# A change to a kernel

A Trainium2 kernel in raw Bass. Each change is traced through the code before it is run; then its result is given, and at the end why.

## The inputs

From the reference program:

~~~python
D_MODEL = 1024
BATCH = 1
SEQ = 512
DEPTH = 1
DEC_BATCH = 8
DEC_SEQ = 4
PAST_LEN = 4096
PAGE_SIZE = 128
D_RNN = D_MODEL
N_LRU_BLOCKS = 16
LRU_BLOCK = D_RNN // N_LRU_BLOCKS
LRU_CONV_W = 4
LRU_C = 8.0
D_CONV = D_MODEL
CONF_CONV_W = 31
N_EXPERTS = 16
N_GROUPS = 4
EXPERTS_PER_GROUP = N_EXPERTS // N_GROUPS
TOP_K = 2
D_EXPERT = D_MODEL // 2
N_IN = 2 * D_RNN + 2 * D_CONV + 2 * D_MODEL
SPLITS = [D_RNN, 2 * D_RNN, 2 * D_RNN + D_CONV, 2 * D_RNN + 2 * D_CONV, 2 * D_RNN + 2 * D_CONV + D_MODEL]
RMS_EPS = 1e-6
LN_EPS = 1e-5
kernel_name = 'hawk_conformer_moe_adaln_step'
~~~

The reference program's inputs, by name, type and shape:

~~~text
x_prompt: float32 [1, 512, 1024]
x_sample: float32 [8, 4, 1024]
state_lru_h: float32 [1, 8, 1024]
state_lru_conv: float32 [1, 8, 3, 1024]
state_conf_conv: float32 [1, 8, 30, 1024]
c_prompt: float32 [1, 1024]
c_sample: float32 [8, 1024]
w_ada: float32 [1, 1024, 6144]
b_ada: float32 [1, 6144]
g_mix: float32 [1, 1024]
g_ffn: float32 [1, 1024]
w_in: float32 [1, 1024, 6144]
b_in: float32 [1, 6144]
lru_conv_w: float32 [1, 4, 1024]
lru_conv_b: float32 [1, 1024]
lru_wa: float32 [1, 16, 64, 64]
lru_ba: float32 [1, 1024]
lru_wx: float32 [1, 16, 64, 64]
lru_bx: float32 [1, 1024]
lru_lambda: float32 [1, 1024]
w_lru_o: float32 [1, 1024, 1024]
conf_conv_w: float32 [1, 31, 1024]
conf_conv_b: float32 [1, 1024]
conf_ln_g: float32 [1, 1024]
conf_ln_b: float32 [1, 1024]
w_conf_o: float32 [1, 1024, 1024]
w_out: float32 [1, 1024, 1024]
w_router: float32 [1024, 16]
b_router: float32 [16]
w_gate: float32 [1, 16, 1024, 512]
w_up: float32 [1, 16, 1024, 512]
w_down: float32 [1, 16, 512, 1024]
g_final: float32 [1024]
~~~

## The kernel

This version passes the check below. Parts that the changes do not touch are left out, as marked.

~~~python
from contextlib import ExitStack
import concourse.bass as bass
from concourse import mybir
F32 = mybir.dt.float32
F32R = mybir.dt.float32r
BF16 = mybir.dt.bfloat16
I32 = mybir.dt.int32
ALU = mybir.AluOpType
ACT = mybir.ActivationFunctionType
AX = mybir.AxisListType.X
P = 128
D = 1024
KC = D // P
TP = 512
NS, TS = 8, 4
TSAMP = NS * TS
T = TP + TSAMP
HALF = T // 2
NSEQ = 1 + NS
TILES = [P, P, P, P, TSAMP]
NT = len(TILES)
GC = 4
GW = GC * P
CT = 32
W3, W30 = 3, 30
# ... lines 26 to 34 left out
MAX_OVER = 2 * T * 4 // (4 * P + 1)
RMS_EPS, LN_EPS = 1e-6, 1e-5
# ... lines 37 to 43 stand in the diff
    s += [("in", G_BC), ("co", 0), ("in", G_BC + 1), ("co", 1)]
    s += [("in", G_BL), ("lo", 0), ("in", G_BL + 1), ("lo", 1)]
    return [(kind, g, c) for kind, g in s for c in range(2)]
def build(nc, a):
    stream = weight_stream()
    split_no, split_at = {}, []
    for n, (kind, g, c) in enumerate(stream):
        if kind in ("in", "lo"):
            split_no[n] = len(split_at)
            split_at.append(n)
    HW = GW // 2
    PIECE = KC * HW
    with ExitStack() as ctx:
        def sb(name, shape, dt=F32):
            return ctx.enter_context(nc.sbuf_tensor(name, shape, dt))
        def sem(name):
            return ctx.enter_context(nc.semaphore(name))
        with ExitStack() as under:
            under.enter_context(nc.sbuf_tensor("raw_place", [P, 2 * PIECE], F32))
            w_hi = under.enter_context(nc.sbuf_tensor("w_hi", [P, 2, KC, HW], F32R))
            w_lo = under.enter_context(nc.sbuf_tensor("w_lo", [P, 2, KC, HW], F32R))
        with ExitStack() as under:
            under.enter_context(nc.sbuf_tensor("unit_raw_place", [P, RAWS * UNIT], F32))
            slot_a = under.enter_context(nc.sbuf_tensor("slot_a", [P, 2, UNIT], F32R))
        ring_a = sb("ring_a", [P, 6 * PIECE])
# ... lines 69 to 72 left out
        region_c = sb("region_c", [P, 13080])
        with ExitStack() as under:
            hm_hi = under.enter_context(nc.sbuf_tensor("hm_hi", [P, KC, T], F32R))
            z_lo = under.enter_context(nc.sbuf_tensor("z_lo", [P, KC, T], F32R))
        with ExitStack() as under:
            under.enter_context(nc.sbuf_tensor("x1_place", [P, 4352 + NT * D], F32))
            xgt_lo = under.enter_context(nc.sbuf_tensor("xgt_lo", [P, KC, P], F32R))
        region_b = sb("region_b", [P, 12288])
        with ExitStack() as under:
            hm_lo = under.enter_context(nc.sbuf_tensor("hm_lo", [P, KC, T], F32R))
        with ExitStack() as under:
            under.enter_context(nc.sbuf_tensor("xg_place", [P, 2 * D], F32))
            xgt_hi = under.enter_context(nc.sbuf_tensor("xgt_hi", [P, KC, P], F32R))
            under.enter_context(nc.sbuf_tensor("act_place", [P, DE], F32))
            act_hi = under.enter_context(nc.sbuf_tensor("act_hi", [P, DE // P, P], F32R))
            under.enter_context(nc.sbuf_tensor("yb_place", [P, 4 * D], F32))
            act_lo = under.enter_context(nc.sbuf_tensor("act_lo", [P, DE // P, P], F32R))
        region_d = sb("region_d", [P, 8704])
        region_e = sb("region_e", [P, 2176])
        def carve(region, at, dims):
            n = 1
            for d in dims:
                n *= d
            v = region[:, at:at + n]
            if len(dims) == 2:
                return v.rearrange("p (a b) -> p a b", a=dims[0])
            if len(dims) == 3:
                return v.rearrange("p (a b c) -> p a b c", a=dims[0], b=dims[1])
# ... lines 101 to 111 stand in the diff
        z = carve(region_c, KC * T, (KC, T))
        u = carve(region_c, 2 * KC * T, (KC, W3 + T))
        merged = carve(region_c, 2 * KC * T, (KC, T))
        hm = carve(region_b, 4352, (KC, T))
        glu = carve(region_b, 4352, (KC, W30 + T))
        glu_s = region_b[:, 8944:8944 + KC * NS * (W30 + TS)].rearrange(
# ... lines 118 to 121 left out
        ln_sq = carve(region_b, 4352, (KC, T))
        dc_sum = carve(region_d, 6528 + 2 * T, (T,))
        tt = carve(region_b, 4352, (GC, T))
        ii = carve(region_b, 4352 + GC * T, (GC, T))
        rec = carve(region_b, 4352 + 2 * GC * T, (GC, T))
        x1 = carve(region_b, 4352, (NT, D))
        gt1_bc = carve(region_b, 0, (2, D))
# ... lines 129 to 137 stand in the diff
        hft = carve(region_d, 2 * D, (2, KC, P))
        xg = [region_d[:, 0:D], region_d[:, D:2 * D], region_e[:, 0:D]]
        xgt = carve(region_d, 2 * D, (KC, P))
        act_g = carve(region_d, 3 * D, (DE,))
# ... lines 142 to 159 left out
        ident = sb("ident", [P, P])
        ones = sb("ones", [P, P])
        tri = sb("tri", [P, P], BF16)
        ones_b = sb("ones_b", [P, P], BF16)
        rt = sb("rt", [P, KC, NVEC])
# ... lines 165 to 171 stand in the diff
        ssq = sb("ssq", [P, NT])
        rstd = sb("rstd", [P, NT])
# ... lines 174 to 181 left out
        valid = sb("valid", [P, NT])
# ... lines 183 to 189 stand in the diff
        acc_scr = nc.dram_tensor("acc_scr", (T + CAP, D), F32, kind="Internal").ap()
        rb = region_b[:, 2 * D:2 * D + 8 * NT * NE].rearrange("p (j t e) -> p j t e", j=8, t=NT)
# ... lines 192 to 218 left out
        ovt = sb("ovt", [P, 1 + MAX_OVER], I32)
        ov4 = sb("ov4", [P, NE])
        ovkey = sb("ovkey", [P, NT])
# ... lines 222 to 228 stand in the diff
        z_hi_ok = sem("z_hi_ok")
        z_lo_ok = sem("z_lo_ok")
# ... lines 231 to 242 stand in the diff
        ov_key = sem("ov_key")
# ... lines 244 to 248 left out
        consts = sem("consts")
# ... lines 250 to 266 stand in the diff
        rms_sqrt = sem("rms_sqrt")
        rstd_ok = sem("rstd_ok")
        x_tr = sem("x_tr")
        xt_dve = sem("xt_dve")
        xt_act = sem("xt_act")
        hm_odd = sem("hm_odd")
        hm_even = sem("hm_even")
        samples_ok = sem("samples_ok")
        pairs = sem("pairs")
# ... lines 276 to 355 left out
        piece_of = {key_n: n for n, key_n in enumerate(stream)}
# ... lines 357 to 359 left out
        work = []
# ... lines 361 to 364 left out
        for h, w in ((0, "co"), (1, "co"), (0, "lo"), (1, "lo")):
            g = (G_BC if w == "co" else G_BL) + h
            for m in range(GC):
# ... lines 368 to 373 left out
                if (h, w, m) == (1, "co", GC - 1):
                    work += [(x, 1, c) for c in range(2) for x in ("r", "i")]
            for m in range(GC):
                work += [(w, h, m)]
                if (h, w, m) == (1, "co", 0):
# ... lines 379 to 385 stand in the diff
                units += [(w, e, c) for w in ("gate", "up") for c in range(2)]
# ... lines 387 to 395 left out
        def last_use(n):
            kind, g, c = stream[n]
            return place[(kind, g, 2 * c + 1)]
        split_after = {}
# ... lines 400 to 407 stand in the diff
            if by_act[n]:
                eng.wait_ge(pair_act, sum(by_act[:n + 1]))
            else:
                eng.wait_ge(pair_dve, n + 1 - sum(by_act[:n + 1]))
        def two(v):
# ... lines 413 to 418 stand in the diff
            def do(self, ins):
                ins.then_inc(self.s, 1)
                self.n += 1
                return ins
            def wait(self):
                self.eng.wait_ge(self.s, self.n)
            def wait_but_one(self):
                self.eng.wait_ge(self.s, self.n - 1)
            def link(self, ins):
                self.do(ins)
                self.wait()
# ... lines 430 to 432 left out
        def _(sp):
            def load(n):
                kind, g, c = stream[n]
                if n >= 2:
                    if n - 2 in split_no:
                        sp.wait_ge(w_lo_ok, split_no[n - 2] + 1)
                    else:
# ... lines 440 to 450 stand in the diff
                for j in range(4):
                    sp.dma_start(bias_t[r][CT * j:CT * j + NSEQ, :], a["b_ada"][:, r * CH + j * GW:r * CH + (j + 1) * GW]
# ... lines 453 to 472 stand in the diff
                                 src[0].rearrange("(c b) i j -> b i c j", b=2)[b]).then_inc(bd_in, 16)
            sp.dma_start(wr[:, :, :], a["w_router"].rearrange("(p k) n -> p k n", p=P)).then_inc(bd_in, 16)
            sp.dma_start(br[:, :], a["b_router"].rearrange("(o n) -> o n", o=1).to_broadcast([P, NE]))\
# ... lines 476 to 491 stand in the diff
            rows_at = piece_of[("in", G_BL, 1)] + 1
            for n in range(10, rows_at):
                load(n)
# ... lines 495 to 499 left out
            sp.dma_start(a["ccp"][0, 0], last_glu[0:W30, :]).then_inc(last_out, 16)
# ... lines 501 to 511 left out
            def spread(dst, j, done):
                src = mod_scr[:, j * D:(j + 1) * D]
                sp.dma_start(dst[:, 0, :], src[0:1, :].to_broadcast([P, D])).then_inc(done, 16)
# ... lines 515 to 520 left out
            sp.dma_start(wo[0], cols(a["w_out"], 0)).then_inc(wo_full[0], 16)
            sp.wait_ge(w_lo_ok, len(split_at))
            sp.dma_start(wo[1], cols(a["w_out"], 1)).then_inc(wo_full[1], 16)
            sp.wait_ge(pairs, place[("in", G_BL + 1, GC - 1)] + 1)
# ... lines 525 to 528 left out
            sp.dma_start(a["hs"][0], last_h[TS:TS * NS + 1:TS, :]).then_inc(hrow_out, 16)
# ... lines 530 to 537 left out
            def load_unit(n):
# ... lines 539 to 543 left out
                else:
                    src = a["w_" + w][0, e].rearrange("(p k) n -> p k n", p=P)[:, 4 * c:4 * c + 4, :]
# ... lines 546 to 569 left out
            for t in range(NT):
                sp.dma_start(ya[0:TILES[t], t, :], acc_scr[t * P:t * P + TILES[t], :]).then_inc(rows_in[t], 16)
            for t in range(NT):
                sp.wait_ge(fin_ok, t + 1)
                dst = a["yp"][0, t * P:(t + 1) * P, :] if t < NT - 1 else a["ys"].rearrange("s t d -> (s t) d")
                sp.dma_start(dst, yo[0:TILES[t], t % 2, :]).then_inc(y_out[t % 2], 16)
# ... lines 576 to 581 left out
        def _(pool):
# ... lines 583 to 586 left out
            ch.wait()
            g.affine_select(out=ident[:, :], in_=ident[:, :], compare_op=ALU.not_equal, fill=1.0,
                            base=0, pattern=[[-1, P]], channel_multiplier=1).then_inc(consts, 1)
            g.affine_select(out=tri[:, :], in_=tri[:, :], compare_op=ALU.is_ge, fill=1.0,
                            base=0, pattern=[[-1, P]], channel_multiplier=1).then_inc(consts, 1)
# ... lines 592 to 600 stand in the diff
            def table(dst, pattern, n, cm=0, base=0):
                r = dst.shape[0]
                ch.link(g.iota(iota_tmp[0:r, 0:n], pattern=pattern, base=base, channel_multiplier=cm))
                ch.link(g.tensor_copy(dst, iota_tmp[0:r, 0:n]))
# ... lines 605 to 614 left out
            ch.link(g.memset(valid[:, :], 0.0))
# ... lines 616 to 622 stand in the diff
            def gate_glu(k):
                n = place[("in", G_CB + k // GC, k % GC)]
                pool.wait_ge(pair_act, sum(by_act[:n + 1]))
                g.tensor_tensor(glu[:, k, W30:], glu[:, k, W30:], sg[:, k % 2, :], ALU.mult).then_inc(conv_ok, 1)
            def split_lo(q):
                pool.wait_ge(w_hi_ok, q + 1)
                g.tensor_tensor(w_lo[:, q % 2], raw[split_at[q] % 2], w_hi[:, q % 2].bitcast(F32), ALU.subtract)\
                 .then_inc(w_lo_ok, 1)
# ... lines 631 to 639 left out
            def add_block(k):
                pool.wait_ge(dc_ok, k + 1)
                if k > 1:
# ... lines 643 to 655 stand in the diff
            split_lo(4)
# ... lines 657 to 713 left out
            g.tensor_copy(tok6[:, :, :, 0:2], tokid[:, :, :].unsqueeze(2).to_broadcast([P, NT, NE, 2])).then_inc(tok_ok, 1)
# ... lines 715 to 747 left out
        @block.scalar
# ... lines 749 to 767 stand in the diff
                act.wait_ge(rows_in[t], 16)
                if t:
                    act.wait_ge(ssq_ok, t)
                s_.activation(junk1[0:n, :], xt[0:n, t, :], ACT.Square, accum_out=ssq[0:n, t:t + 1]).then_inc(ssq_ok, 1)
            act.wait_ge(rms_ask, 1)
            s_.activation(nt1[:, :], ssq[:, :], ACT.Sqrt).then_inc(rms_sqrt, 1)
            act.wait_ge(rstd_ok, 1)
# ... lines 775 to 810 stand in the diff
                kind, g, m = work[n]
                act.wait_ge(pairs, n + 1)
                if kind == "in":
                    k = (g % 2) * GC + m
                    bias = rt[:, k, R_BIN + g // 2:R_BIN + g // 2 + 1]
# ... lines 816 to 848 left out
            def first_taps(k):
# ... lines 850 to 854 left out
                ins = s_.activation(dc[:, k, 0:TP], glu[:, k, 0:TP], ACT.Identity, bias=rt[:, k, R_CB:R_CB + 1],
                                    scale=taps[:, 0:1])
# ... lines 857 to 936 left out
            def y_rows(e):
# ... lines 938 to 942 left out
                s_.activation(yb[:, s, :].rearrange("p (h n) -> p h n", h=2), ps[:, 5:7, :], ACT.Copy,
                              scale=w_slot[:, e:e + 1]).then_inc(y_act, 1)
# ... lines 945 to 972 left out
            with act.If(n_over > 0):
                with act.Fori(0, n_over) as k:
                    act.wait_ge(ov_pe, k * 5 + 3)
                    s_.activation(act_g, ps[:, 0, :], ACT.Silu).then_inc(ov_act, 1)
# ... lines 977 to 986 left out
        @block.tensor
# ... lines 988 to 1074 stand in the diff
            def rows_out(src, cols0, n, done):
                for k in range(KC):
# ... lines 1077 to 1082 stand in the diff
                        pe.wait_ge(w_lo_ok, split_no[f] + 1)
                    else:
                        pe.wait_ge(raw_full[f % 2], 16 * (f // 2 + 1))
                    drained(pe, n - 2)
# ... lines 1087 to 1092 left out
                    ins.then_inc(pairs, 1)
                elif kind in ("r", "i"):
# ... lines 1095 to 1108 stand in the diff
                elif kind == "var":
                    drained(pe, n - 2)
# ... lines 1111 to 1126 stand in the diff
                    rows_out(hlast, 0, 33, 2)
            drained(pe, len(work) - 1)
            drained(pe, len(work) - 2)
            pe.wait_ge(merged_ok, KC)
            def w_out(t):
# ... lines 1132 to 1279 left out
        def _(dve):
# ... lines 1281 to 1293 stand in the diff
            def newton(n, lo, hi):
                r, q, w = rstd[0:n, lo:hi], nt1[0:n, lo:hi], ssq[0:n, lo:hi]
                ch.link(v.reciprocal(r, q))
                ch.link(v.tensor_tensor(q, r, r, ALU.mult))
                ch.link(v.scalar_tensor_tensor(q, q, -0.5, w, ALU.mult, ALU.mult))
# ... lines 1299 to 1324 stand in the diff
                v.tensor_scalar(hm[:, k, 0:TP], hm[:, k, 0:TP], amod[:, k, 0:1], modt[:, k, 0:1], ALU.mult, ALU.add)\
                 .then_inc(hm_even, 1)
            def hm_second(k):
# ... lines 1328 to 1352 stand in the diff
            ch.link(v.reciprocal(y2, y2))
# ... lines 1354 to 1363 left out
            def conformer(k):
# ... lines 1365 to 1379 left out
                ch.wait()
# ... lines 1381 to 1385 left out
                v.tensor_scalar(dc[:, k, TP:], dc[:, k, TP:], rt[:, k, R_CB:R_CB + 1], None, ALU.add).then_inc(dc_ok, 1)
# ... lines 1387 to 1761 left out
            for t in range(NT + 1):
# ... lines 1763 to 1776 left out
                ch.wait()
                if t < NT:
                    v.tensor_tensor(xr, xr, y1, ALU.add).then_inc(fin_dve, 1)
                if t:
# ... lines 1781 to 1783 left out
                    if t >= 3:
# ... lines 1785 to 1794 stand in the diff
    import numpy as _np
# ... lines 1796 to 1798 left out
    arrays, aps = {}, {}
    for name in _INS:
        x = _np.ascontiguousarray(inputs[name])
        arrays[f"in_{name}"] = x
# ... lines 1803 to 1808 stand in the diff
~~~

## The check

Each version is built for the chip and then run in the instruction-level simulator with its race detector on. The run must end, and the outputs must be finite and agree with the reference within bounds. A version can fail by a data race, a semaphore race, a deadlock, NaN or inf, wrong values, a read of memory that it has not written, or a refusal by the build. The simulator fills memory that was never written with NaN and refuses most reads of bytes that still belong to an earlier tile.

## Change 1, to the kernel above

~~~diff
--- before.py
+++ after.py
@@ -37,7 +37,8 @@
 assert MORE == 4
 R_LCONV, R_H0, R_CW, R_LW = 0, 24, 32, 63
 R_CB, R_LNG, R_LNB, R_BA, R_BX, R_LAM, R_GMIX, R_LB, R_BIN = 67, 68, 69, 70, 71, 72, 73, 74, 75
-NVEC = 81
+R_BSH, R_BSC, R_C = 81, 82, 83
+NVEC = 92
 G_U, G_GATE, G_CA, G_CB, G_BL, G_BC = 0, 2, 4, 6, 8, 10
 def weight_stream():
     s = [("in", g) for g in (G_CA, G_CB, G_CA + 1, G_CB + 1, G_U, G_U + 1, G_GATE, G_GATE + 1)]
@@ -101,11 +102,13 @@
             return v
         raw = [carve(ring_a, s * PIECE, (KC, HW)) for s in range(2)]
         CH = 4 * GW
-        ada_w = [ring_a[:, 2 * PIECE + i * CH:2 * PIECE + (i + 1) * CH] for i in range(4)] +\
-            [region_c[:, 5120 + i * CH:5120 + (i + 1) * CH] for i in range(3)] + [region_d[:, D:D + CH]]
+        ada_w = [[carve(x, at, (KC, 2 * P)) for x, at in two_of] for two_of in
+                 (((region_d, 4352), (region_d, 6400)), ((region_c, 5120), (region_c, 7168)),
+                  ((region_c, 9216), (region_b, 8704)), ((region_d, 6400), (region_c, 0)))]
+        strips = region_c[:, 11264:11264 + P]
         ada_b = [region_c[:, KC * T + i * CH:KC * T + (i + 1) * CH] for i in range(2)]
-        bias_t = [region_c[:, 11264:11264 + GW], region_d[:, 4352:4352 + GW], region_d[:, 4352 + GW:4352 + 2 * GW]]
-        mod_r = [region_c[:, 11776:11776 + GW], region_d[:, 5376:5376 + GW], region_d[:, 5376 + GW:5376 + 2 * GW]]
+        bias_t = [None, region_d[:, 4352:4352 + GW], region_d[:, 4352 + GW:4352 + 2 * GW]]
+        mod_r = [None, region_d[:, 5376:5376 + GW], region_d[:, 5376 + GW:5376 + 2 * GW]]
         wo = [carve(region_c, KC * T, (KC, GW)), carve(ring_a, 0, (KC, GW))]
         xt = carve(region_c, 0, (NT, D))
         dc = carve(region_c, 0, (KC, T))
@@ -129,9 +132,6 @@
         g2_bc = carve(region_b, 2 * D, (2, D))
         sh2_bc = carve(region_b, 9472, (2, D))
         last_glu = carve(region_b, 10880, (D,))
-        vec = carve(region_d, 0, (D,))
-        sconf = carve(region_d, 6 * D, (2, D))
-        crow = carve(region_d, 3 * D, (D,))
         xc = carve(region_d, 4352, (GC, T))
         last_u = carve(region_d, 7616, (D,))
         hf = carve(region_d, 0, (2, D))
@@ -165,7 +165,8 @@
         sct = sb("sct", [P, KC, CT])
         gate_w = [sb("wa_bd", [P, KC, P]), sb("wx_bd", [P, KC, P])]
         hlast = sb("hlast", [P, KC, 1 + TSAMP])
-        modt = sb("modt", [P, 2 * KC, NSEQ])
+        modt = sb("modt", [P, KC, NSEQ])
+        amul = sb("amul", [P, 2, NSEQ])
         amod = sb("amod", [P, KC, NSEQ])
         sp4 = sb("sp4", [P, KC])
         spt = sb("spt", [P, 4, KC])
@@ -183,7 +184,7 @@
         wr = sb("wr", [P, KC, NE])
         br = sb("br", [P, NE])
         zero_row = region_e[:, 0:D]
-        iota_tmp = region_d[:, 8192:8192 + P].bitcast(I32)
+        iota_tmp = region_d[:, 8448:8448 + P].bitcast(I32)
         ps = ctx.enter_context(nc.psum_tensor("ps", [P, 8, 512], F32))
         mod_scr = nc.dram_tensor("mod_scr", (NSEQ, 6 * D), F32, kind="Internal").ap()
         hf_scr = nc.dram_tensor("hf_scr", (T, D), F32, kind="Internal").ap()
@@ -222,7 +223,7 @@
         raw_full = [sem(f"raw_full{s}") for s in range(2)]
         w_hi_ok = sem("w_hi_ok")
         w_lo_ok = sem("w_lo_ok")
-        ada_in = [sem(f"ada_in{k}") for k in range(KC)]
+        ada_in = [sem(f"ada_in{b}") for b in range(4)]
         ada_more = [sem(f"ada_more{c}") for c in range(2)]
         ada_k = sem("ada_k")
         wo_full = [sem(f"wo_full{h}") for h in range(2)]
@@ -231,12 +232,12 @@
         hm_hi_ok = sem("hm_hi_ok")
         hm_lo_ok = sem("hm_lo_ok")
         zeroed = sem("zeroed")
-        crow_in = sem("crow_in")
-        vec_in = sem("vec_in")
-        sconf_in = sem("sconf_in")
+        params_in = sem("params_in")
+        states_in = sem("states_in")
+        strips_ok = sem("strips_ok")
         bd_in = sem("bd_in")
         rows_in = [sem(f"rows_in{t}") for t in range(NT)]
-        bias_in = [sem(f"bias_in{r}") for r in range(3)]
+        bias_in = [None] + [sem(f"bias_in{r}") for r in (1, 2)]
         ssq_clear = sem("ssq_clear")
         x1_half = sem("x1_half")
         idx_cp = sem("idx_cp")
@@ -250,17 +251,10 @@
         pool_step = sem("pool_step")
         dve_step = sem("dve_step")
         act_step = sem("act_step")
-        csilu = sem("csilu")
-        c_tr = sem("c_tr")
         sct_ok = sem("sct_ok")
-        vec_tr = sem("vec_tr")
-        rt_ok = sem("rt_ok")
-        sconf_tr = sem("sconf_tr")
-        sconf_ok = sem("sconf_ok")
         ada_ok = sem("ada_ok")
         modt_tr = sem("modt_tr")
         modt_ok = sem("modt_ok")
-        xn_ok = sem("xn_ok")
         xn_dve = sem("xn_dve")
         ssq_ok = sem("ssq_ok")
         rms_ask = sem("rms_ask")
@@ -379,7 +373,8 @@
                     work += [(x, 1, c) for c in range(2, GC) for x in ("r", "i")]
         by_act = [w[0] not in ("co", "lo") for w in work]
         place = {w: n for n, w in enumerate(work)}
-        ada_after = {2 + c: c for c in range(2 * KC)}
+        ada_after = {3 + c: c for c in range(2 * KC)}
+        ada_done = 4 * KC
         units = []
         for e in range(NE + 1):
             if e < NE:
@@ -400,8 +395,10 @@
         for q in range(2, len(split_at)):
             at = max([last_use(split_at[q - 2])] + [last_use(m) for m in range(split_at[q] - 1) if m not in split_no])
             split_after.setdefault(at, []).append(q)
+        def bank(n):
+            return 4 if n == 2 else 2 * (n % 2)
         def pair(n):
-            return ps[:, 2 * (n % 2):2 * (n % 2) + 2, 0:HALF]
+            return ps[:, bank(n):bank(n) + 2, 0:HALF]
         def drained(eng, n):
             if n < 0:
                 return
@@ -413,6 +410,8 @@
             return v.rearrange("p (h t) -> p h t", h=2)
         def seqs(v):
             return v.rearrange("p (s t) -> p s t", s=NS)
+        def x_bank(t):
+            return (0, 2, 4, 0, 2)[t]
         class Chain:
             def __init__(self, eng, s):
                 self.eng, self.s, self.n = eng, s, 0
@@ -440,11 +439,13 @@
                         sp.wait_ge(pairs, last_use(n - 2) + 1)
                 sp.dma_start(raw[n % 2], source[kind][0].rearrange("(k p) n -> p k n", p=P)
                              [:, :, g * GW + c * HW:g * GW + (c + 1) * HW]).then_inc(raw_full[n % 2], 16)
-            def load_ada(k):
-                sp.dma_start(ada_w[k], a["w_ada"][0][k * P:(k + 1) * P, 0:CH]).then_inc(ada_in[k], 16)
+            def load_ada(b):
+                for h in range(2):
+                    sp.dma_start(ada_w[b][h], a["w_ada"][0].rearrange("(k p) n -> p k n", p=P)
+                                 [:, :, h * D + 2 * b * P:h * D + 2 * (b + 1) * P]).then_inc(ada_in[b], 16)
             def load_ada_more(c):
                 r, k = 1 + c // KC, c % KC
-                sp.wait_ge(ada_k, max(KC + c - 1, KC))
+                sp.wait_ge(ada_k, ada_done + max(c - 1, 0))
                 sp.dma_start(ada_b[c % 2], a["w_ada"][0][k * P:(k + 1) * P, r * CH:(r + 1) * CH])\
                   .then_inc(ada_more[c % 2], 16)
             def load_bias(r):
@@ -453,20 +454,21 @@
                                  .to_broadcast([NSEQ, GW])).then_inc(bias_in[r], 16)
             for t in range(NT):
                 sp.dma_start(xt[0:TILES[t], t, :], x_rows(t)).then_inc(rows_in[t], 16)
-            for k in range(6):
-                load_ada(k)
             load(0)
-            load_ada(6)
-            load_ada(7)
-            sp.wait_ge(zeroed, 2)
-            load_bias(0)
+            load_ada(0)
+            load_ada(1)
             load(1)
-            for h in range(2):
-                sp.dma_start(sconf[0:120, h, :], a["state_conf_conv"][0, 4 * h:4 * h + 4]
-                             .rearrange("s j d -> (s j) d")).then_inc(sconf_in, 16)
+            load_ada(2)
+            sp.wait_ge(ada_k, KC)
+            sp.wait_ge(x_tr, 2)
+            load_ada(3)
+            load(2)
+            sp.wait_ge(zeroed, 4)
             for r in (1, 2):
                 load_bias(r)
-            sp.wait_ge(zeroed, 4)
+            sp.wait_ge(ada_k, 3 * KC)
+            sp.dma_start(glu_s, a["conv_states"].rearrange("p (k s t) -> p k s t", k=KC, s=NS)).then_inc(states_in, 16)
+            load(3)
             for w, src in zip(gate_w, (a["lru_wa"], a["lru_wx"])):
                 for b in range(2):
                     sp.dma_start(w[64 * b:64 * b + 64, :, 64 * b:64 * b + 64],
@@ -476,16 +478,16 @@
               .then_inc(bd_in, 16)
             sp.dma_start(a["ccs"][0, :, 0:W30 - TS, :], a["state_conf_conv"][0, :, TS:W30, :])\
               .then_inc(outs_done, 16)
-            sp.wait_ge(zeroed, 5)
             sp.dma_start(acc_scr.rearrange("(t p) d -> p t d", p=96),
                          zero_row[0:96, :].unsqueeze(1).to_broadcast([96, (T + CAP) // 96, D])).then_inc(y_clear, 16)
             sp.wait_ge(x_tr, NT)
             for i in range(KC):
-                load(2 + i)
+                if i >= 2:
+                    load(2 + i)
                 load_ada_more(2 * i)
                 load_ada_more(2 * i + 1)
             def store_mod(r):
-                sp.wait_ge(ada_ok, 1 + r)
+                sp.wait_ge(ada_ok, r)
                 for j in range(4):
                     sp.dma_start(mod_scr[:, r * CH + j * GW:r * CH + (j + 1) * GW], mod_r[r][CT * j:CT * j + NSEQ, :])\
                       .then_inc(mod_store, 16)
@@ -592,9 +594,6 @@
             g.memset(ones_b[:, :], 1.0)
             g.memset(ones[:, :], 1.0).then_inc(consts, 1)
             g.memset(sct[:, :, :], 0.0).then_inc(zeroed, 1)
-            for b in bias_t:
-                ins = g.memset(b, 0.0)
-            ins.then_inc(zeroed, 1)
             for w in gate_w:
                 g.memset(w[:, :, :], 0.0).then_inc(zeroed, 1)
             g.memset(zero_row, 0.0).then_inc(zeroed, 1)
@@ -616,7 +615,7 @@
             ch.link(g.memset(valid[:, 0:NT - 1], 1.0))
             ch.link(g.memset(valid[0:TSAMP, NT - 1:NT], 1.0))
             g.memset(eps_ln[:, :], LN_EPS).then_inc(consts, 1)
-            pool.wait_ge(rt_ok, 1)
+            pool.wait_ge(params_in, 16)
             for k in range(KC):
                 g.tensor_copy(u_s[:, k, :, 0:W3], rt[:, k, R_LCONV:R_LCONV + NS * W3]
                               .rearrange("p (s j) -> p s j", j=W3)).then_inc(us_ok, 1)
@@ -643,13 +642,17 @@
                     pool.wait_ge(dc_summed, k - 1)
                 g.tensor_tensor(dc_sum, dc[:, 0, :] if k == 1 else dc_sum, dc[:, k, :], ALU.add).then_inc(dc_summed, 1)
             split_lo(0)
+            pool.wait_ge(ada_k, KC)
+            for b in bias_t[1:]:
+                ins = g.memset(b, 0.0)
+            ins.then_inc(zeroed, 1)
             split_lo(1)
             pool.wait_ge(hm_lo_ok, KC)
             g.memset(glu[:, :, 0:W30], 0.0).then_inc(conv_new, 1)
             split_lo(2)
             split_lo(3)
             pool.wait_ge(y_clear, 16)
-            pool.wait_ge(sconf_ok, 4)
+            pool.wait_ge(states_in, 16)
             gate_glu(0)
             products(0)
             gate_glu(1)
@@ -749,19 +752,11 @@
         def _(act):
             s_ = nc.scalar
             ch = Chain(act, act_step)
-            s_.dma_start(crow[0:1, :], a["c_prompt"]).then_inc(crow_in, 16)
-            s_.dma_start(crow[1:NSEQ, :], a["c_sample"]).then_inc(crow_in, 16)
-            rows = [(R_LCONV, a["state_lru_conv"][0].rearrange("s j d -> (s j) d")),
-                    (R_H0, a["state_lru_h"][0]), (R_CW, a["conf_conv_w"][0]), (R_LW, a["lru_conv_w"][0]),
-                    (R_CB, a["conf_conv_b"]), (R_LNG, a["conf_ln_g"]), (R_LNB, a["conf_ln_b"]),
-                    (R_BA, a["lru_ba"]), (R_BX, a["lru_bx"]), (R_LAM, a["lru_lambda"]),
-                    (R_GMIX, a["g_mix"]), (R_LB, a["lru_conv_b"]),
-                    (R_BIN, a["b_in"][0].rearrange("(r d) -> r d", d=D))]
-            for r, src in rows:
-                s_.dma_start(vec[r:r + src.shape[0], :], src).then_inc(vec_in, 16)
-            act.wait_ge(crow_in, 32)
-            s_.activation(crow[0:NSEQ, :], crow[0:NSEQ, :], ACT.Silu).then_inc(csilu, 1)
-            junk1 = region_b[:, 8704:8704 + D]
+            s_.dma_start(rt[:, :, :], a["params"].rearrange("p (k r) -> p k r", k=KC)).then_inc(params_in, 16)
+            act.wait_ge(params_in, 16)
+            act.wait_ge(zeroed, 1)
+            s_.activation(sct[:, :, 0:NSEQ], rt[:, :, R_C:R_C + NSEQ], ACT.Silu).then_inc(sct_ok, 1)
+            junk1 = region_b[:, 0:D]
             act.wait_ge(ssq_clear, 1)
             for t in range(NT):
                 n = TILES[t]
@@ -775,36 +770,31 @@
             def xt_copy(t):
                 act.wait_ge(x_tr, t + 1)
                 s_.activation(hm[:, :, t * P:t * P + TILES[t]],
-                              ps[:, 4 + 2 * (t % 2):6 + 2 * (t % 2), :].rearrange("p b (k c) -> p (b k) c", c=P)
+                              ps[:, x_bank(t):x_bank(t) + 2, :].rearrange("p b (k c) -> p (b k) c", c=P)
                               [:, :, 0:TILES[t]], ACT.Copy).then_inc(xt_act, 1)
-            for t in (0, 2, 4):
-                n = TILES[t]
-                s_.activation(xt[0:n, t, :], xt[0:n, t, :], ACT.Copy, scale=rstd[0:n, t:t + 1]).then_inc(xn_ok, 1)
-            for t in (0, 2, 4):
-                xt_copy(t)
             def split_hi(q):
                 n = split_at[q]
                 act.wait_ge(raw_full[n % 2], 16 * (n // 2 + 1))
                 if q >= 2:
                     act.wait_ge(pairs, last_use(split_at[q - 2]) + 1)
-                else:
-                    act.wait_ge(ada_k, 4)
                 s_.activation(w_hi[:, q % 2], raw[n % 2], ACT.Copy).then_inc(w_hi_ok, 1)
             split_hi(0)
-            act.wait_ge(modt_ok, 1)
+            for t in (0, 2, 4):
+                xt_copy(t)
             act.wait_ge(xt_dve, 2)
             act.wait_ge(xt_act, 3)
-            for k in range(KC):
-                if k % 2:
-                    s_.activation(hm[:, k, 0:TP], hm[:, k, 0:TP], ACT.Identity, bias=modt[:, k, 0:1],
-                                  scale=amod[:, k, 0:1]).then_inc(hm_odd, 1)
-                    act.wait_ge(hm_odd, (k + 1) // 2)
-                else:
-                    act.wait_ge(hm_even, k // 2 + 1)
-                if k == 0:
-                    act.wait_ge(samples_ok, 1)
+            for b in range(4):
+                act.wait_ge(modt_ok, b + 1)
+                k = 2 * b + 1
+                s_.activation(hm[:, k, 0:TP], hm[:, k, 0:TP], ACT.Identity, bias=modt[:, k, 0:1],
+                              scale=amod[:, k, 0:1]).then_inc(hm_odd, 1)
+                act.wait_ge(samples_ok, b + 1)
+                act.wait_ge(hm_even, b + 1)
+                s_.activation(hm_hi[:, k - 1, :], hm[:, k - 1, :], ACT.Copy).then_inc(hm_hi_ok, 1)
+                act.wait_ge(hm_odd, b + 1)
                 s_.activation(hm_hi[:, k, :], hm[:, k, :], ACT.Copy).then_inc(hm_hi_ok, 1)
-            split_hi(1)
+                if b == 1:
+                    split_hi(1)
             act.wait_ge(sp_ask, 1)
             s_.activation(spt[:, 1, :], spt[:, 0, :], ACT.Exp, scale=-1.0).then_inc(sp_exp, 1)
             def drain(n):
@@ -988,87 +978,86 @@
         def _(pe):
             mm, tr = nc.tensor.matmul, nc.tensor.transpose
             pe.wait_ge(consts, 3)
-            pe.wait_ge(csilu, 1)
-            for k in range(KC):
-                ins = tr(ps[:, 0, k * NSEQ:(k + 1) * NSEQ], crow[0:NSEQ, k * P:(k + 1) * P], ident[0:NSEQ, 0:NSEQ])
-            ins.then_inc(c_tr, 1)
-            pe.wait_ge(vec_in, 16 * 13)
-            for k in range(KC):
-                ins = tr(ps[:, 1 + k // 4, (k % 4) * NVEC:(k % 4 + 1) * NVEC], vec[0:NVEC, k * P:(k + 1) * P],
-                         ident[0:NVEC, 0:NVEC])
-            ins.then_inc(vec_tr, 1)
-            pe.wait_ge(sct_ok, 1)
-            def ada(bank, k, w):
+            def ada(b_, k, w):
                 for j in range(4):
-                    ins = mm(ps[CT * j:CT * (j + 1), bank, :], sct[:, k, :], w[:, j * GW:(j + 1) * GW],
+                    ins = mm(ps[CT * j:CT * (j + 1), b_, :], sct[:, k, :], w[:, j * GW:(j + 1) * GW],
                              start=(k == 0), stop=(k == KC - 1))
                 ins.then_inc(ada_k, 1)
-            def ada_first(k):
-                pe.wait_ge(ada_in[k], 16)
-                ada(3, k, ada_w[k])
+            def ada_strips(b):
+                pe.wait_ge(ada_in[b], 32)
+                if b:
+                    pe.wait_ge(strips_ok, b)
+                for k in range(KC):
+                    for j in range(4):
+                        ins = mm(ps[CT * j:CT * (j + 1), 6, 0:P], sct[:, k, :],
+                                 ada_w[b][j // 2][:, k, (j % 2) * P:(j % 2 + 1) * P], start=(k == 0), stop=(k == KC - 1))
+                    ins.then_inc(ada_k, 1)
+            def ada_turn(b):
+                pe.wait_ge(strips_ok, b + 1)
+                if b:
+                    pe.wait_ge(modt_ok, b)
+                tr(ps[:, 7, 0:P], strips, ident[:, :]).then_inc(modt_tr, 1)
             def ada_next(c):
                 pe.wait_ge(ada_more[c % 2], 16 * (c // 2 + 1))
                 ada(4 + 2 * (c // KC), c % KC, ada_b[c % 2])
-            xn_order = {0: 1, 2: 2, 4: 3}
             def x_turn(t):
                 n = TILES[t]
-                if t in xn_order:
-                    pe.wait_ge(xn_ok, xn_order[t])
-                else:
-                    pe.wait_ge(xn_dve, (t + 1) // 2)
-                if t >= 2:
-                    if t % 2:
-                        pe.wait_ge(xt_dve, (t - 1) // 2)
-                    else:
-                        pe.wait_ge(xt_act, t // 2)
+                pe.wait_ge(xn_dve, t + 1)
+                if t == 3:
+                    pe.wait_ge(xt_act, 1)
+                if t == 4:
+                    pe.wait_ge(xt_dve, 1)
                 for k in range(KC):
-                    ins = tr(ps[:, 4 + 2 * (t % 2) + k // 4, (k % 4) * P:(k % 4) * P + n],
+                    ins = tr(ps[:, x_bank(t) + k // 4, (k % 4) * P:(k % 4) * P + n],
                              xt[0:n, t, k * P:(k + 1) * P], ident[0:n, 0:n])
                 ins.then_inc(x_tr, 1)
-            ada_first(0)
-            ada_first(1)
-            x_turn(0)
-            ada_first(2)
-            x_turn(1)
-            x_turn(2)
-            ada_first(3)
-            x_turn(3)
-            x_turn(4)
-            for k in range(4, KC):
-                ada_first(k)
-            pe.wait_ge(ada_ok, 1)
-            for k in range(4):
-                ins = tr(ps[:, 0, k * P:(k + 1) * P], mod_r[0][:, k * P:(k + 1) * P], ident[:, :])
-            ins.then_inc(modt_tr, 1)
-            def conv_states():
-                pe.wait_ge(sconf_in, 32)
-                pe.wait_ge(xt_dve, 2)
-                pe.wait_ge(xt_act, 3)
-                for b in range(4):
-                    if b >= 2:
-                        pe.wait_ge(sconf_ok, b - 1)
-                    for j in range(4):
-                        k, h = 2 * b + j // 2, j % 2
-                        ins = tr(ps[:, 5 + 2 * (b % 2), j * 120:(j + 1) * 120], sconf[0:120, h, k * P:(k + 1) * P],
-                                 ident[0:120, 0:120])
-                    ins.then_inc(sconf_tr, 1)
+            def first_part(n, k0, k1):
+                kind, g, m = work[n]
+                q = split_no[piece_of[(kind, g, m // 2)]]
+                pe.wait_ge(w_lo_ok, q + 1)
+                for k in range(k0, k1):
+                    pe.wait_ge(hm_lo_ok, k + 1)
+                    for w, xs in ((w_hi, (hm_hi, hm_lo)), (w_lo, (hm_hi,))):
+                        for x in xs:
+                            for h in range(2):
+                                ins = mm(ps[:, bank(n) + h, 0:HALF], w[:, q % 2, k, (m % 2) * P:(m % 2 + 1) * P],
+                                         x[:, k, h * HALF:(h + 1) * HALF], start=(k == 0 and w is w_hi and x is hm_hi),
+                                         stop=(k == KC - 1 and w is w_lo))
+                if k1 == KC:
+                    ins.then_inc(pairs, 1)
+            for t in range(NT):
+                x_turn(t)
+            pe.wait_ge(sct_ok, 1)
+            ada_strips(0)
+            ada_turn(0)
+            ada_strips(1)
+            ada_turn(1)
+            for b in range(2):
+                for n in range(2):
+                    first_part(n, 2 * b, 2 * b + 2)
+            ada_strips(2)
+            ada_turn(2)
+            first_part(2, 0, 4)
+            ada_strips(3)
+            ada_turn(3)
+            for b in (2, 3):
+                for n in range(3):
+                    first_part(n, 2 * b, 2 * b + 2)
             def chunk(n, w, m, rhs):
                 for k in range(KC):
                     pe.wait_ge(sn_ok, k + 1)
                     for h in range(2):
-                        ins = mm(ps[:, 2 * (n % 2) + h, 0:HALF], w[:, k, m * P:(m + 1) * P],
+                        ins = mm(ps[:, bank(n) + h, 0:HALF], w[:, k, m * P:(m + 1) * P],
                                  rhs[:, k, h * HALF:(h + 1) * HALF], start=(k == 0), stop=(k == KC - 1))
                 return ins
             def chunk_split(n, q, m, x_hi, x_lo):
                 for k in range(KC):
-                    if n == 0:
-                        pe.wait_ge(hm_lo_ok, k + 1)
                     if x_hi is z_hi and k % GC == 0:
                         pe.wait_ge(z_lo_ok, k // GC + 1)
                     for w, xs in ((w_hi, (x_hi, x_lo)), (w_lo, (x_hi,))):
                         for x in xs:
                             for h in range(2):
-                                ins = mm(ps[:, 2 * (n % 2) + h, 0:HALF], w[:, q % 2, k, m * P:(m + 1) * P],
+                                ins = mm(ps[:, bank(n) + h, 0:HALF], w[:, q % 2, k, m * P:(m + 1) * P],
                                          x[:, k, h * HALF:(h + 1) * HALF], start=(k == 0 and w is w_hi and x is x_hi),
                                          stop=(k == KC - 1 and w is w_lo))
                 return ins
@@ -1077,6 +1066,8 @@
                     ins = tr(ps[0:n, 4 + k // 4, (k % 4) * P:(k % 4 + 1) * P], src[:, k, cols0:cols0 + n], ident[:, :])
                 ins.then_inc(last_tr, 1)
             for n, (kind, g, m) in enumerate(work):
+                if n < 3:
+                    continue
                 if kind in ("in", "co", "lo"):
                     f = piece_of[(kind, g, m // 2)]
                     if f in split_no:
@@ -1095,14 +1086,14 @@
                     drained(pe, n - 2)
                     pe.wait_ge(xc_ok, g * GC + m + 1)
                     for h in range(2):
-                        ins = mm(ps[:, 2 * (n % 2) + h, 0:HALF], gate_w[kind == "i"][:, g * GC + m, :],
+                        ins = mm(ps[:, bank(n) + h, 0:HALF], gate_w[kind == "i"][:, g * GC + m, :],
                                  xc[:, m, h * HALF:(h + 1) * HALF], start=True, stop=True)
                     ins.then_inc(pairs, 1)
                 elif kind == "mean":
                     drained(pe, n - 2)
                     pe.wait_ge(dc_summed, KC - 1)
                     for h in range(2):
-                        ins = mm(ps[:, 2 * (n % 2) + h, 0:HALF], ones[:, :], dc_sum[:, h * HALF:(h + 1) * HALF],
+                        ins = mm(ps[:, bank(n) + h, 0:HALF], ones[:, :], dc_sum[:, h * HALF:(h + 1) * HALF],
                                  start=True, stop=True)
                     ins.then_inc(pairs, 1)
                     rows_out(glu, TP, 62, 0)
@@ -1111,16 +1102,16 @@
                     for k in range(KC):
                         pe.wait_ge(sq_ok, k + 1)
                         for h in range(2):
-                            ins = mm(ps[:, 2 * (n % 2) + h, 0:HALF], ones[:, :], ln_sq[:, k, h * HALF:(h + 1) * HALF],
+                            ins = mm(ps[:, bank(n) + h, 0:HALF], ones[:, :], ln_sq[:, k, h * HALF:(h + 1) * HALF],
                                      start=(k == 0), stop=(k == KC - 1))
                     ins.then_inc(pairs, 1)
                     pe.wait_ge(last_sb, 1)
                     rows_out(u, TP, 35, 1)
                 if (kind, g, m) == ("in", G_U, GC - 1):
                     pe.wait_ge(bd_in, 16 * 6)
-                if n == 1:
-                    conv_states()
                 if n in ada_after:
+                    if n == 3:
+                        drained(pe, 2)
                     ada_next(ada_after[n])
                 if (kind, g, m) == ("lo", 0, 0):
                     pe.wait_ge(last_sb, 2)
@@ -1281,13 +1272,6 @@
             v = nc.vector
             ch = Chain(dve, dve_step)
             v.memset(ssq[:, :], 1.0).then_inc(ssq_clear, 1)
-            dve.wait_ge(c_tr, 1)
-            dve.wait_ge(zeroed, 1)
-            v.tensor_copy(sct[:, :, 0:NSEQ], ps[:, 0, 0:KC * NSEQ].rearrange("p (k s) -> p k s", k=KC)).then_inc(sct_ok, 1)
-            dve.wait_ge(vec_tr, 1)
-            ch.link(v.tensor_copy(rt[:, 0:4, :], ps[:, 1, 0:4 * NVEC].rearrange("p (k r) -> p k r", k=4)))
-            v.tensor_copy(rt[:, 4:8, :], ps[:, 2, 0:4 * NVEC].rearrange("p (k r) -> p k r", k=4)).then_inc(rt_ok, 1)
-            dve.wait_ge(rt_ok, 1)
             dve.wait_ge(ssq_ok, NT)
             v.tensor_scalar(ssq[:, :], ssq[:, :], 1.0 / D, RMS_EPS, ALU.mult, ALU.add).then_inc(rms_ask, 1)
             dve.wait_ge(rms_sqrt, 1)
@@ -1299,26 +1283,17 @@
                 return v.scalar_tensor_tensor(r, q, 1.5, r, ALU.add, ALU.mult)
             newton(P, 0, NT).then_inc(rstd_ok, 1)
             dve.wait_ge(rstd_ok, 1)
-            for t in (1, 3):
-                v.tensor_scalar(xt[:, t, :], xt[:, t, :], rstd[:, t:t + 1], None, ALU.mult).then_inc(xn_dve, 1)
+            for t in range(NT):
+                n = TILES[t]
+                v.tensor_scalar(xt[0:n, t, :], xt[0:n, t, :], rstd[0:n, t:t + 1], None, ALU.mult).then_inc(xn_dve, 1)
             for t in (1, 3):
                 dve.wait_ge(x_tr, t + 1)
-                v.tensor_copy(hm[:, :, t * P:(t + 1) * P], ps[:, 6:8, :].rearrange("p b (k c) -> p (b k) c", c=P))\
-                 .then_inc(xt_dve, 1)
+                v.tensor_copy(hm[:, :, t * P:(t + 1) * P], ps[:, x_bank(t):x_bank(t) + 2, :]
+                              .rearrange("p b (k c) -> p (b k) c", c=P)).then_inc(xt_dve, 1)
             def mod_finish(r):
-                dve.wait_ge(ada_k, KC * (r + 1))
+                dve.wait_ge(ada_k, ada_done + KC * r)
                 dve.wait_ge(bias_in[r], 16 * 4)
-                v.tensor_tensor(mod_r[r], ps[:, (3, 4, 6)[r], :], bias_t[r], ALU.add).then_inc(ada_ok, 1)
-            mod_finish(0)
-            dve.wait_ge(modt_tr, 1)
-            ch.link(v.tensor_copy(modt[:, :, :].rearrange("p (q k) s -> p q k s", q=4),
-                                  ps[:, 0, :].rearrange("p (k q s) -> p q k s", k=4, q=4)[:, :, :, 0:NSEQ]))
-            ins = v.scalar_tensor_tensor(amod[:, :, :], modt[:, KC:, :], 1.0,
-                                         rt[:, :, R_GMIX:R_GMIX + 1].to_broadcast([P, KC, NSEQ]), ALU.add, ALU.mult)
-            ins.then_inc(modt_ok, 1)
-            dve.wait_ge(modt_ok, 1)
-            dve.wait_ge(xt_act, 3)
-            dve.wait_ge(xt_dve, 2)
+                v.tensor_tensor(mod_r[r], ps[:, (0, 4, 6)[r], :], bias_t[r], ALU.add).then_inc(ada_ok, 1)
             def per_step(x):
                 return x.unsqueeze(3).to_broadcast([P, x.shape[1], NS, TS])
             def hm_scale(k):
@@ -1328,25 +1303,36 @@
                 dve.wait_ge(hm_hi_ok, k + 1)
                 v.tensor_tensor(hm_lo[:, k, :], hm[:, k, :], hm_hi[:, k, :].bitcast(F32), ALU.subtract)\
                  .then_inc(hm_lo_ok, 1)
-            samples = hm[:, :, TP:].rearrange("p k (s t) -> p k s t", s=NS)
-            ch.do(v.tensor_tensor(samples, samples, per_step(amod[:, :, 1:]), ALU.mult))
-            hm_scale(0)
-            ch.wait()
-            v.tensor_tensor(samples, samples, per_step(modt[:, 0:KC, 1:]), ALU.add).then_inc(samples_ok, 1)
-            for k in range(KC):
-                if k % 2 == 0 and k + 2 < KC:
-                    hm_scale(k + 2)
-                hm_second(k)
+            def modulation(b):
+                dve.wait_ge(ada_k, KC * (b + 1))
+                v.tensor_copy(strips, ps[:, 6, 0:P]).then_inc(strips_ok, 1)
+                ks = slice(2 * b, 2 * b + 2)
+                def row(x):
+                    return rt[:, ks, x:x + 1].to_broadcast([P, 2, NSEQ])
+                dve.wait_ge(modt_tr, b + 1)
+                turned = ps[:, 7, 0:P].rearrange("p (j s) -> p j s", s=CT)
+                ch.do(v.tensor_tensor(modt[:, ks, :], turned[:, 0:2, 0:NSEQ], row(R_BSH), ALU.add))
+                ch.link(v.scalar_tensor_tensor(amul[:, :, :], turned[:, 2:4, 0:NSEQ], 1.0, row(R_BSC), ALU.add, ALU.add))
+                v.tensor_tensor(amod[:, ks, :], amul[:, :, :], row(R_GMIX), ALU.mult).then_inc(modt_ok, 1)
+            dve.wait_ge(params_in, 16)
+            for b in range(4):
+                modulation(b)
+                dve.wait_ge(modt_ok, b + 1)
+                if b == 0:
+                    dve.wait_ge(xt_act, 3)
+                    dve.wait_ge(xt_dve, 2)
+                ks = slice(2 * b, 2 * b + 2)
+                samples = hm[:, ks, TP:].rearrange("p k (s t) -> p k s t", s=NS)
+                ch.do(v.tensor_tensor(samples, samples, per_step(amod[:, ks, 1:]), ALU.mult))
+                hm_scale(2 * b)
+                ch.wait()
+                v.tensor_tensor(samples, samples, per_step(modt[:, ks, 1:]), ALU.add).then_inc(samples_ok, 1)
+                for k in (2 * b, 2 * b + 1):
+                    hm_second(k)
             lam = rt[:, :, R_LAM]
             ch.link(v.tensor_scalar(spt[:, 0, :], lam, -1.0, None, ALU.mult))
             v.tensor_tensor(spt[:, 0, :], spt[:, 0, :], lam, ALU.max).then_inc(sp_ask, 1)
             ch.link(v.tensor_copy(spt[:, 3, :], lam))
-            for b in range(4):
-                dve.wait_ge(sconf_tr, b + 1)
-                for k in range(2):
-                    ins = v.tensor_copy(glu_s[:, 2 * b + k, :, 0:W30],
-                                        ps[:, 5 + 2 * (b % 2), k * 240:(k + 1) * 240].rearrange("p (s j) -> p s j", s=NS))
-                ins.then_inc(sconf_ok, 1)
             dve.wait_ge(sp_exp, 1)
             e_, y_, y2, acc = spt[:, 1, :], spt[:, 0, :], spt[:, 2, :], sp4[:, :]
             ch.link(v.tensor_scalar(y2, e_, 2.0, None, ALU.add))
@@ -1785,10 +1771,9 @@
                         dve.wait_ge(y_out[(t - 1) % 2], 16 * ((t - 1) // 2))
                     v.scalar_tensor_tensor(yo[0:n_, (t - 1) % 2, :], x1[0:n_, t - 1, :], rstd[0:n_, t - 1:t],
                                            gfin_bc[0:n_, :], ALU.mult, ALU.mult).then_inc(fin_ok, 1)
-_INS = ['x_prompt', 'x_sample', 'state_lru_h', 'state_lru_conv', 'state_conf_conv', 'c_prompt', 'c_sample',
-        'w_ada', 'b_ada', 'g_mix', 'g_ffn', 'w_in', 'b_in', 'lru_conv_w', 'lru_conv_b', 'lru_wa', 'lru_ba',
-        'lru_wx', 'lru_bx', 'lru_lambda', 'w_lru_o', 'conf_conv_w', 'conf_conv_b', 'conf_ln_g', 'conf_ln_b',
-        'w_conf_o', 'w_out', 'w_router', 'b_router', 'w_gate', 'w_up', 'w_down', 'g_final']
+_ROWS = ['state_lru_conv', 'state_lru_h', 'conf_conv_w', 'lru_conv_w', 'conf_conv_b', 'conf_ln_g', 'conf_ln_b',
+         'lru_ba', 'lru_bx', 'lru_lambda', 'g_mix', 'lru_conv_b', 'b_in']
+_INS = ['x_prompt', 'x_sample', 'state_conf_conv', 'w_ada', 'b_ada', 'g_ffn', 'w_in', 'lru_wa', 'lru_wx', 'w_lru_o', 'w_conf_o', 'w_out', 'w_router', 'b_router', 'w_gate', 'w_up', 'w_down', 'g_final']
 _OUTS = [('yp', (1, 512, 1024)), ('ys', (8, 4, 1024)), ('hp', (1, 1, 1024)), ('lcp', (1, 1, 3, 1024)),
          ('ccp', (1, 1, 30, 1024)), ('hs', (1, 8, 1024)), ('lcs', (1, 8, 3, 1024)), ('ccs', (1, 8, 30, 1024))]
 def kernel(**inputs):
@@ -1803,6 +1788,15 @@
         aps[name] = nc.dram_tensor(f"in_{name}", x.shape, mybir.dt.from_np(x.dtype), kind="ExternalInput").ap()
     for name, shape in _OUTS:
         aps[name] = nc.dram_tensor(f"out_{name}", shape, F32, kind="ExternalOutput").ap()
+    def feed(name, x):
+        arrays[f"in_{name}"] = x = _np.ascontiguousarray(x)
+        aps[name] = nc.dram_tensor(f"in_{name}", x.shape, mybir.dt.from_np(x.dtype), kind="ExternalInput").ap()
+    rows = [_np.reshape(inputs[name], (-1, D)) for name in _ROWS]
+    rows += [_np.reshape(inputs["b_ada"], (-1, D))[0:2], _np.reshape(inputs["c_prompt"], (-1, D)),
+             _np.reshape(inputs["c_sample"], (-1, D))]
+    feed("params", _np.concatenate(rows).reshape(NVEC, KC, P).transpose(2, 1, 0).reshape(P, KC * NVEC))
+    states = _np.reshape(inputs["state_conf_conv"], (NS, W30, KC, P)).transpose(3, 2, 0, 1)
+    feed("conv_states", _np.pad(states, ((0, 0), (0, 0), (0, 0), (0, TS))).reshape(P, KC * NS * (W30 + TS)))
     build(nc, aps)
     r = _run(nc, [arrays], core_ids=[0])
     return tuple(r.results[0][f"out_{name}"] for name, _ in _OUTS)
~~~

### Trace

1. Hunks in order.
- R_BSH=81, R_BSC=82, R_C=83, NVEC=92.
- ada_w becomes four pairs of [KC, 256] carves in regions b, c and d; strips is new in region_c; the r=0 entries of bias_t and mod_r go.
- vec, sconf and crow are removed; modt shrinks to [P,KC,9]; amul is new; iota_tmp moves to region_d 8448.
- Semaphores: ada_in goes from 8 to 4; params_in, states_in and strips_ok are added.
- ada_after shifts by one, ada_done=32, bank(2)=4, and x_bank is added.
- SP load order; Pool memset of bias_t and its waits; ACT prologue; PE prologue with first_part; DVE modulation; host packing.

2. Parameter rows. The _ROWS counts are 24+8+31+4+1+1+1+1+1+1+1+1+6=81, and 2+1+8 gives 92. R_LCONV 0, R_H0 24, R_CW 32, R_LW 63, R_CB 67 through R_BIN 75..80 match that order. b_ada rows 0 and 1 are shift and scale; row 83 is c_prompt. `reshape(NVEC, KC, P).transpose(2, 1, 0)` gives [p,k,r], which is the view of rt. Values agree.

3. ada_w extents. Each carve is 8*256=2048 words.
- b0: region_d 4352..6400 and 6400..8448; iota_tmp at 8448..8576 is clear, inside 8704.
- b1: region_c 5120..7168, 7168..9216.
- b2: region_c 9216..11264, region_b 8704..10752.
- b3: region_d 6400..8448, region_c 0..2048.
strips is at 11264..11392. xt takes region_c 0..5120.
hm_hi overlays region_c from 0: KC*T=4352 words, so 0..4352. z_lo then covers 4352..8704. hm_hi therefore shares bytes with xt and with b3's second half at 0..2048.

4. Question: does hm_hi get written while PE still reads ada_w[3][1]? ACT writes `hm_hi[:, k - 1, :]` at b=0 once `modt_ok` reaches 1, for k=0 and 1. Each chunk is T=544 words, so chunks 0..3 cover 0..2176, which includes all of 0..2048. The b3 strip is loaded by SP into region_c 0..2048 after `ada_k >= 8` and `x_tr >= 2`. ada_strips(3) runs on PE after first_part(n, 0..4), and first_part reads hm_hi[:, 0..3]. The bytes would hold both at once, unless hm_hi is not at region_c.

5. The placement of hm_hi is tested next. `with ExitStack() as under` after region_c allocates hm_hi and z_lo, releases them, then opens x1_place of 4352+5120=9472 words and xgt_lo, and then region_b. The overlaid names come before the region they overlay: raw_place, w_hi and w_lo stand before ring_a. Hence hm_hi lies under region_b, 0..4352, and z_lo at region_b 4352..8704. Likewise hm_lo comes before region_d: region_d 0..4352. Step 4's conflict is corrected: hm_hi does not touch region_c.

6. Region checks with this placement. b2 second half at region_b 8704..10752: hm is region_b 4352..8704, so clear of it. glu is 4352..4352+8*(30+544)=8944, overlapping 8704..8944; glu_s is 8944 plus 8*8*34=2176, to 11120. glu_s load waits `ada_k >= 3*KC`, which is strip 2's last matmul. The Pool memset of glu's first 30 columns waits `hm_lo_ok >= KC`, long after ada_k 24. junk1 is region_b 0..1024 in hm_hi's place; ACT writes both, and hm_hi is behind modt_ok, which is behind rstd_ok and the rms chain that waited ssq_ok. Ordered.
hm_lo at region_d 0..4352 is clear of b0. b3's first half, 6400..8448, replaces b0's second half after ada_k 8. Its second half replaces xt rows t=0 and t=1 (words 0..2048), read by x_turn(0) and x_turn(1), closed by `x_tr >= 2`. xt rows are also written by DVE scaling before those transposes, via xn_dve.

7. Bias memset: bias_t[1..2] at region_d 4352..5376 sits in b0's first half; Pool waits ada_k 8. zeroed increments are sct 1, two gates 3, zero_row 4, bias 5. Pool is in order, so `zeroed >= 4` on SP for load_bias does not mean the bias memset ran. Question: do the gate memsets carry one increment each? `for w in gate_w: g.memset(...).then_inc(zeroed, 1)` is two. So before bias: 1+2+1=4. SP waits `ada_k >= 8`, then `zeroed >= 4`, then `load_bias(1)` writes region_d 4352 onward by DMA.

8. That is followed through. Pool's bias memset comes after `split_lo(0)`, which waits `w_hi_ok >= 1`, then `pool.wait_ge(ada_k, KC)`, with `ins.then_inc(zeroed, 1)` making the count 5. SP's earlier waits before load_bias are ada_k 8, x_tr 2, and load(2)'s own. load(2) has n-2=0; stream piece 0 is ("in", G_CA, 0), which is in split_no, so it waits `w_lo_ok >= 1`. That is split_lo(0), which precedes the memset on Pool; it does not cover the memset. The earlier code put the bias memset second, and waited zeroed 2 for bias 0 and 4 for bias 1 and 2.9. Could another line order it? Pool publishes the memset through zeroed reaching 5 and, in program order, later through w_lo_ok 2. Between load(2) and `load_bias(r)` SP waits neither: load(3), which needs w_lo_ok 2, comes after. In the passing code zeroed counted sct 1, bias 2, gates 4, zero_row 5; there 4 covered the bias. Now 4 covers zero_row and the removed `sp.wait_ge(zeroed, 5)` is gone with it. The Pool memset of bias_t rows 0..127 and the DMAs into partitions CT*j..CT*j+8 of the same words are therefore unordered. Both become ready at about the same moment, after w_lo_ok 1 and ada_k 8. If the memset lands second, b_ada for shift/scale rows is zeroed and values are wrong too.

10. Remaining waits, for an earlier stop. PE: x_turn(3) into bank 0 waits xt_act 1; x_turn(4) into bank 2 waits xt_dve 1, and t=1 was copied from bank 2. Strips: bank 6 is rewritten behind strips_ok b; bank 7 behind modt_ok b, which follows the linked reads of turned. amul is rewritten only after modt_ok b+1 was waited.
Before strips 2, first_part(0) needs w_lo_ok 1 and hm_lo_ok 4, both available; n=2 needs w_lo_ok 2, from split_hi(1) at ACT b=1, which needs modt_ok 2 from ada_turn(1), already issued. No cycle.
Bank 4 for n=2: xt_copy(2) is finished since DVE waits xt_act 3 before hm_lo. ada_next at n=3 rewrites bank 4 behind drained(2).

11. ada_b loads: 4352..6400 and 6400..8448 of region_c, behind ada_k 32 and x_tr 5; strips at 11264 is clear of them. Of the new operands, sct is written by ACT from rt after params_in and zeroed 1; PE reads it behind sct_ok. The removed rt_ok is replaced by params_in on Pool and DVE, and ACT's later rt reads follow its own params_in wait. In the host pad, TS extra columns make 34 per sequence, matching glu_s.

12. Weighing: no refusal or cycle shows, and the deciding lines are printed. The fault is the bias load against Pool's memset, with no wait between on any schedule. The Trainium skill's overview says the engines are independent processors that meet only through semaphores, so nothing else orders it. The race detector should report it before any value comparison; wrong values are only a possible later symptom.

Verdict before the run: it fails with a data race (chance of passing: 6 in 100).

### Result

The version failed with a data race.

~~~text
RaceCondition: Single-core race (core 0)
WRITE(region_d) without proper synchronization with prior op WRITE(region_d) which is Pool instruction #49, but this WRITE is only synchronized with Pool instructions through #48. The current op is SDMA packets on HWDGE queue of SP (qSPDynamicHW) engines 0,1,2,3,4,5,6,7,8 (#16 on engine 0).
Prior Instruction I-571 :  PL Memset wait:S[ada_k]>=8 out=[dt.float32@region_d_set+4352:[[8704, 128], [1, 512]]] mode=Const constant=0 
Current Instruction I-72 :  SP DMACopy wait:S[zeroed]>=4 out=[dt.float32@region_d_set+4352:[[8704, 9], [1, 512]]] in=[dt.float32@in_b_ada_set+2048:[[0, 9], [1, 512]]] queue=qSPDynamicHW mode=Copy oob_is_err=True cce_op=AluOpType.bypass single_packet=False ant_dge_precooked=True  update:S[bias_in1]+=16
~~~

## Trying a fix

Step 8 found it: Pool instruction #49 is the `bias_t` memset at `region_d` 4352, the SP DMA the `load_bias(1)` write there. `zeroed` reaches 4 with `zero_row`; only 5 publishes the memset, so SP has to wait for 5, directly before both bias loads.

~~~diff
--- before.py
+++ after.py
@@ -464,5 +464,5 @@
             load_ada(3)
             load(2)
-            sp.wait_ge(zeroed, 4)
+            sp.wait_ge(zeroed, 5)
             for r in (1, 2):
                 load_bias(r)
~~~

At 5 both bias memsets are complete, as are the gate and `zero_row` memsets before them. The new risk is a cycle: the fifth increment needs `w_hi_ok` 1 and `ada_k` 8, whose loads SP issued earlier, and SP has already passed `ada_k` 8, so none shows. A second fault could still hide in the moved carves against left-out lines, such as the Pool clears of `u`; that is the main doubt. Chance of passing: 83 in 100.

The patched version passed the check.

The pass confirms that the race is cured: the bias loads now start after both memsets, and no second fault shows, the `u` clears included, which were a guess at left-out lines. "only 5 publishes the memset" holds among `zeroed` counts alone; as step 9 found, `w_lo_ok` 2 publishes it too. The cure keeps the whole change; SP now issues nothing past this wait until both memsets are done. The patched version was not run on a chip.

## Why change 1 failed

The deciding rule is that a threshold on a shared semaphore covers a write only if the count cannot be reached without an increment made by that write or by an instruction ordered after it. It comes from the message and from the Trainium skill's overview, where engines synchronize only through semaphores. Before the change, the bias memset was the second increment and the wait for 2 protected all three bias loads. A chip would be exposed too: a memset landing late would zero loaded bias rows (not run).

The trace in hindsight. The verdict was right, and steps 7 and 8 decided it. Step 3 is false in "hm_hi overlays region_c from 0", and step 4 built a false suspicion on it, "The bytes would hold both at once", which step 5 corrected: `hm_hi` lies under region_b. Step 8 is also false in "4 for bias 1 and 2": in the passing kernel `sp.wait_ge(zeroed, 4)` came after those loads. Step 9, which begins within the text of step 8, is false in "b_ada for shift/scale rows is zeroed" if it means the two rows that step 2 names: `load_bias` now runs for r=1 and 2, so columns from 2048 of `b_ada`, while shift and scale for the mixer come through `params`. Step 12 is loose in "with no wait between on any schedule": `sp.wait_ge(zeroed, 4)` stands between; it is too low.

To carry over. When an initializing write is moved on its engine, recount the shared semaphore's increments in the new issue order and check that the threshold waited for before each dependent access still covers that write, or that another wait does.
